# A change to a kernel

A Trainium2 kernel in Tile for eight cores. Each change is traced through the code before it is run; then its result is given, and at the end why.

## The inputs

From the reference program:

~~~python
D_MODEL = 1024
BATCH = 1
SEQ = 1024
DEPTH = 1
CHUNK = 64
Q_BLOCK = 128
MIX_WIDTH = D_MODEL
GLA_WIDTH = MIX_WIDTH // 2
DSA_WIDTH = MIX_WIDTH - GLA_WIDTH
GLA_HEADS = 4
GLA_DV = GLA_WIDTH // GLA_HEADS
GLA_DK = GLA_DV // 2
GLA_QK = GLA_HEADS * GLA_DK
GLA_LOWRANK = 16
GLA_TAU = 16.0
DSA_HEADS = 8
DSA_DH = DSA_WIDTH // DSA_HEADS
IDX_HEADS = 8
IDX_DIM = 64
TOPK_MAX = 256
D_FF = 2816
LN_EPS = 1e-5
RMS_EPS = 1e-6
DEEPNORM_ALPHA = (2.0 * DEPTH) ** 0.25
DEEPNORM_BETA = (8.0 * DEPTH) ** -0.25
IN_SPLITS = (GLA_QK, GLA_QK, GLA_WIDTH, GLA_WIDTH, GLA_LOWRANK,
             DSA_WIDTH, DSA_WIDTH, DSA_WIDTH, IDX_HEADS * IDX_DIM, IDX_DIM, IDX_HEADS)
IN_TOTAL = 2 * GLA_QK + 2 * GLA_WIDTH + GLA_LOWRANK + 3 * DSA_WIDTH + IDX_HEADS * IDX_DIM + IDX_DIM + IDX_HEADS
kernel_name = "hymba_gla_dsa_macaron_deepnorm"
_drawn_inputs = setup_float32
def setup_float32(seed: int = 0) -> dict:
    key = jax.random.key(0)
    ks = jax.random.split(key, 17)
    nrm = lambda k, shape, fan_in, gain=1.0: jax.random.normal(k, shape, jnp.float32) * (gain * fan_in ** -0.5)
    return {
        "x": jax.random.normal(ks[0], (BATCH, SEQ, D_MODEL), jnp.float32),
        "w_in": nrm(ks[1], (DEPTH, D_MODEL, IN_TOTAL), D_MODEL),
        "w_gla_a2": nrm(ks[2], (DEPTH, GLA_LOWRANK, GLA_QK), GLA_LOWRANK),
        "b_gla_a": 0.1 * jax.random.normal(ks[3], (DEPTH, GLA_QK), jnp.float32),
        "gla_norm_g": 1.0 + 0.02 * jax.random.normal(ks[4], (DEPTH, GLA_DV), jnp.float32),
        "w_out": nrm(ks[5], (DEPTH, MIX_WIDTH, D_MODEL), MIX_WIDTH, DEEPNORM_BETA),
        "ffn1_w_gu": nrm(ks[6], (DEPTH, D_MODEL, 2 * D_FF), D_MODEL),
        "ffn1_w_down": nrm(ks[7], (DEPTH, D_FF, D_MODEL), D_FF, DEEPNORM_BETA),
        "ffn2_w_gu": nrm(ks[8], (DEPTH, D_MODEL, 2 * D_FF), D_MODEL),
        "ffn2_w_down": nrm(ks[9], (DEPTH, D_FF, D_MODEL), D_FF, DEEPNORM_BETA),
        "ln1_g": 1.0 + 0.02 * jax.random.normal(ks[10], (DEPTH, D_MODEL), jnp.float32),
        "ln1_b": 0.02 * jax.random.normal(ks[11], (DEPTH, D_MODEL), jnp.float32),
        "ln2_g": 1.0 + 0.02 * jax.random.normal(ks[12], (DEPTH, D_MODEL), jnp.float32),
        "ln2_b": 0.02 * jax.random.normal(ks[13], (DEPTH, D_MODEL), jnp.float32),
        "ln3_g": 1.0 + 0.02 * jax.random.normal(ks[14], (DEPTH, D_MODEL), jnp.float32),
        "ln3_b": 0.02 * jax.random.normal(ks[15], (DEPTH, D_MODEL), jnp.float32),
    }
def setup_float32(seed=0):
    import zlib
    import numpy as np
    out = dict(_drawn_inputs(seed))
    spreads = {}
    factors = {'b_gla_a': 6.666,
     'gla_norm_g': 24.136,
     'ln2_g': 2.863,
     'ln2_b': 2.716,
     'ln3_g': 8.246,
     'ln3_b': 8.229}
    for name, (base, spread) in spreads.items():
        noise = np.random.default_rng([zlib.crc32(name.encode()), seed]).standard_normal(out[name].shape)
        drawn = base * np.exp(spread * noise) if base else spread * noise
        out[name] = __import__('jax').numpy.asarray(drawn.astype(out[name].dtype))
    for name, factor in factors.items():
        out[name] = (out[name] * factor).astype(out[name].dtype)
    return out
def setup_inputs():
    return {k: jnp.asarray(v).astype(jnp.bfloat16) for k, v in setup_float32(0).items()}
~~~

## The kernel

This version passes the check below. Parts that the changes do not touch are left out, as marked.

~~~python
import numpy as np
from concourse import mybir, bass
from concourse.libnrt import PhysicalAddress, get_dma_mask_from_physical, logical_to_physical_core_id
BF = mybir.dt.bfloat16
F16 = mybir.dt.float16
F32 = mybir.dt.float32
ALU = mybir.AluOpType
ACT = mybir.ActivationFunctionType
AX = mybir.AxisListType
ALPHA = 2.0 ** 0.25
LN_EPS = 1e-5
RMS_EPS = 1e-6
GQ, GK, GV, GG, GA = 0, 256, 512, 1024, 1536
DQ, DK, DV, IQ, IK, IW = 1552, 2064, 2576, 3088, 3600, 3664
FF = 2816
HF = FF // 2
CLAMP = 38.0
NBIS = 12
WARM1, WARM1B, WARM2, WARM2B = 9, 2, 7, 4
BIG = 2.0 ** 100
DEPTH = 3
SWAP_EV = (3,)
BLK = ((0, 512), (512, 768), (768, 896), (896, 1024))
PIECES = (slice(0, 512), slice(512, 1024))
LAST = 0.125 / 2 ** (NBIS - 1)
def input_shard_spec():
    return {"x": (None, ("core_a", "core_b"), None)}
def target(arm, r):
    lg = arm.logical - arm.logical % 8 + r
    phys = logical_to_physical_core_id(lg, arm.node_id_4, trn_type="TRN2")
    pa = PhysicalAddress.from_phys(phys, node_id=arm.node_id_4)
    return dict(pid=pa.pnc, routing_id=pa.rid), get_dma_mask_from_physical(int(arm) % 128, phys)
def consts():
    import ml_dtypes
    bf = ml_dtypes.bfloat16
    ident = np.eye(128).astype(bf)
    tri = np.triu(np.ones((128, 128)))
    neg = np.zeros((16, 1024), np.float32)
# ... lines 39 to 41 left out
    for me in range(8):
        for a in range(8):
            for b in range(8):
                pref[me, a * 8 + b] = 1.0 if a < b < me else 0.0
            pref[me, 64 + a] = 1.0 if a < me else 0.0
    return ident, tri.astype(bf), (tri / -16.0).astype(np.float32), neg.astype(bf), pref
def kernel(tc, ins, outs):
    nc = tc.nc
# ... lines 50 to 61 left out
    G = [list(range(8))]
    V, S, T, PL = nc.vector, nc.scalar, nc.tensor, nc.gpsimd
    pid = nc.sync.partition_id()
    h = pid % 2
    hpe = nc.tensor.partition_id() % 2
    with tc.sbuf_pool(name="sb", bufs=1) as P, tc.sbuf_pool(name="wp", bufs=20) as WP, \
            tc.sbuf_pool(name="rot", bufs=2) as RP, \
            tc.manual_schedule(engines={mybir.EngineType.PE, mybir.EngineType.Activation,
                                        mybir.EngineType.DVE, mybir.EngineType.Pool}):
        pr = P.tile([128, 1024], BF, name="pr")
        ik_all = P.tile([128, 8, 128], BF, name="ik_all")
        k_all = P.tile([128, 8, 512], BF, name="k_all")
        v_all = P.tile([128, 8, 512], BF, name="v_all")
        st_all = P.tile([128, 8, 256], BF, name="st_all")
        bl_all = P.tile([128, 8, 2], F32, name="bl_all")
        fin = P.tile([128, 8, 1024], BF, name="fin")
        PL.memset(fin[:, 1:8, :].rearrange("p a b -> p (a b)").bitcast(F32), 0.0)
        wz = RP.tile([128, 512], BF, name="rl", bufs=4)
        V.memset(wz[:].bitcast(F32), 0.0)
        xs = P.tile([128, 2, 1024], BF, name="xs")
        for i in range(2):
            nc.scalar.dma_start(out=xs[:, i, :], in_=x[0, i * 128:i * 128 + 128, :])
        ident = P.tile([128, 128], BF, name="ident")
        nc.scalar.dma_start(out=ident[:], in_=ident_d[:, :])
        lnp = P.tile([32, 128], BF, name="lnp")
        for i, nm in enumerate(["ln1_g", "ln1_b", "ln2_g", "ln2_b"]):
            nc.scalar.dma_start(out=lnp[8 * i:8 * i + 8, :], in_=ins[nm][0].rearrange("(k p) -> k p", p=128))
        chain = []
        hold = []
        def weight_dma(**kw):
            d = nc.sync.dma_start(**kw)
            while hold:
                tc.add_manual_dep(d.ins, hold.pop().ins.name,
                                  mybir.DependencyInfo(mybir.DependencyClass.Sync, mybir.DependencyReason.DATA),
                                  reason="queue hold")
            if len(chain) >= DEPTH:
                tc.add_manual_dep(d.ins, chain[-DEPTH].ins.name,
                                  mybir.DependencyInfo(mybir.DependencyClass.Sync, mybir.DependencyReason.DATA),
                                  reason="queue depth")
            chain.append(d)
        def wtile():
            return WP.tile([128, 8, 256], BF, name="w")
        def load_cols(src, c0, n=256, dst=None, d0=0):
            t = dst if dst is not None else wtile()
            weight_dma(out=t[:, :, d0:d0 + n],
                              in_=src.rearrange("(k p) c -> p k c", p=128)[:, :, bass.ds(c0, n)])
            return t
# ... lines 109 to 115 left out
        def load_rows(src, r0, nblk):
            t = wtile()
            v = t[:].rearrange("p k c -> p (k c)").rearrange("p (b c) -> p b c", c=1024)
            weight_dma(out=v[:, 0:nblk, :],
                              in_=src[bass.ds(r0, nblk * 128), :].rearrange("(b p) c -> p b c", p=128))
            return v
# ... lines 122 to 126 left out
        neg = P.tile([128, 1024], BF, name="neg")
        posm = P.tile([128, 1024], BF, name="posm", tag="b3")
# ... lines 129 to 131 left out
        pref = P.tile([128, 72], F32, name="pref")
        nc.sync.dma_start(out=pref[:], in_=pref_d[bass.ds(pid, 1), :].partition_broadcast(128))
        tri = P.tile([128, 128], BF, name="tri")
        nc.sync.dma_start(out=tri[:], in_=tri_d[:, :])
        cum = P.tile([128, 128], F32, name="cum")
        nc.sync.dma_start(out=cum[:], in_=cum_d[:, :])
        a2 = P.tile([16, 256], BF, name="a2")
        nc.sync.dma_start(out=a2[:], in_=ins["w_gla_a2"][0])
        bgl = P.tile([1, 256], BF, name="bgl")
        nc.sync.dma_start(out=bgl[:], in_=ins["b_gla_a"][0:1, :])
        gng = P.tile([128, 128], BF, name="gng")
        nc.sync.dma_start(out=gng[:], in_=ins["gla_norm_g"][0:1, :].partition_broadcast(128))
        def bc_row(nm, tag, eng=nc.scalar):
            t = P.tile([128, 1024], BF, name=nm + "b", tag=tag)
            eng.dma_start(out=t[:], in_=ins[nm][0:1, :].partition_broadcast(128))
            return t
        xo = P.tile([128, 1024], BF, name="xo", tag="b4")
        nc.sync.dma_start(out=xo[:], in_=x[0, bass.ds(h * 128, 128), :])
        gb1, bb1 = bc_row("ln1_g", "gb", nc.sync), bc_row("ln1_b", "bb", nc.sync)
        wi = wtile()
        for src, n, d in ((IK, 64, 0), (IK, 72, 64), (GA, 16, 136)):
# ... lines 153 to 156 left out
        c004 = P.tile([128, 1], F32, name="c004")
        V.memset(c004[:], 0.004)
        c80 = P.tile([128, 1], F32, name="c80")
        V.memset(c80[:], 80.0)
        stepc = P.tile([128, NBIS, 2], F32, name="stepc")
# ... lines 162 to 166 left out
        ones = P.tile([1, 128], BF, name="ones")
        V.memset(ones[:], 1.0)
        epsl = P.tile([128, 1], F32, name="epsl")
        V.memset(epsl[:], LN_EPS)
        epsl2 = P.tile([128, 1], F32, name="epsl2")
        V.memset(epsl2[:], LN_EPS / ALPHA ** 2)
        mhalf = P.tile([128, 4], F32, name="mhalf")
        V.memset(mhalf[:], -0.5)
        def ln_stats(st, nm, split=True, eps=None):
            mv = P.tile([128, 3], F32, name="mv" + nm)
            V.bn_aggr(mv[:, 0:2], st[:])
            if split:
                V.tensor_scalar(mv[:, 2:3], mv[:, 0:1], -1.0, None, op0=ALU.mult)
            r = P.tile([128, 2], F32, name="rstd" + nm)
            S.activation(r[:, 0:1], mv[:, 1:2], ACT.Ln, bias=(eps or epsl)[:])
            S.activation(r[:, 0:1], r[:, 0:1], ACT.Exp, scale=-0.5)
            if split:
                S.activation(r[:, 1:2], r[:, 0:1], ACT.Copy, scale=mv[:, 2:3])
            return mv, r
        def layer_z(st, halves, nm, z, split, eps=None):
            mv, r = ln_stats(st, nm, split, eps)
            for i in range(2):
                zi = z[:, i * 512:(i + 1) * 512]
                if i and split:
                    S.activation(zi, halves[i], ACT.Identity, scale=r[:, 0:1], bias=r[:, 1:2])
                else:
                    V.tensor_scalar(zi, halves[i], mv[:, 0:1], r[:, 0:1], op0=ALU.subtract, op1=ALU.mult)
        def to_T(PP, z, gb, dst, groups):
            for eng, ks in groups:
                ps = PP.tile([128, 8, 128], BF, name="tr")
                for k in ks:
                    T.transpose(ps[:, k, :], z[:, k * 128:(k + 1) * 128], ident[:])
                for k in ks:
                    gs, bs = gb[:, k:k + 1], gb[:, 8 + k:9 + k]
                    if eng is S:
                        S.activation(dst[:, k, :], ps[:, k, :], ACT.Identity, scale=gs, bias=bs)
                    else:
                        V.tensor_scalar(dst[:, k, :], ps[:, k, :], gs, bs, op0=ALU.mult, op1=ALU.add)
        cc_cm = tc.collective(replica_groups=G, shared_outs=[pr[:], ik_all[:], k_all[:], v_all[:], st_all[:], bl_all[:], fin[:]],
                               sems=21)
        with cc_cm as cc:
            s_ik, s_k, s_v, s_st = cc.sems[0:4]
            s_pr = cc.sems[4:6]
            s_fin = [cc.sems[6:13], cc.sems[13:20]]
            s_bl = cc.sems[20]
            with tc.psum_pool(name="ps1", bufs=2) as PP:
                count = [0]
                def mm():
                    count[0] += 1
                    return PP.tile([128, 512], F32, name="mm", bufs=6)
                def warm(n):
                    ps = mm()
                    for _ in range(n):
                        T.matmul(ps[:], ident[:], wsrc, start=True, stop=True)
                ps0 = mm()
                for _ in range(8):
                    T.matmul(ps0[:], wz[:, 0:128], wz[:], start=True, stop=True)
                xT = P.tile([128, 8, 256], BF, name="xT", tag="xT")
                for tk in range(2):
                    ps = PP.tile([128, 8, 128], BF, name="tr")
                    for k in range(8):
                        T.transpose(ps[:, k, :], xs[:, tk, k * 128:(k + 1) * 128], ident[:])
                    V.tensor_copy(xT[:, :, tk * 128:(tk + 1) * 128], ps[:])
                hT = P.tile([128, 11, 256], BF, name="hT", tag="hT")
                for j0 in range(0, 11, 2):
                    js = [j for j in (j0, j0 + 1) if j < 11]
                    pss = {j: mm() for j in js}
                    for half in range(2):
                        for j in js:
                            if j < 10:
                                wt = (g1, u1)[half][j // 2]
                                c0 = (j % 2) * 128
                            else:
                                wt = last1
                                c0 = half * 128
# ... lines 242 to 244 left out
                    for j in js:
                        sg = RP.tile([128, 256], BF, name="sg")
                        S.activation(sg[:], pss[j][:, 0:256], ACT.Silu)
                        V.tensor_tensor(hT[:, j, :], sg[:], pss[j][:, 256:512], op=ALU.mult)
                psl = PP.tile([128, 32], BF, name="psl", tag="tr")
                T.transpose(psl[:], lnp[:], ident[0:32, 0:32])
                lnT = P.tile([128, 32], F32, name="lnT")
                V.tensor_copy(lnT[:], psl[:])
                snd = P.tile([128, 1024], BF, name="snd", tag="b1")
                v1 = P.tile([128, 1024], F32, name="v1", tag="fA")
                pre = P.tile([128, 1024], F32, name="pre", tag="fB")
                S.preload_act_table_set("natural_log_exp_and_others")
                bn1 = P.tile([128, 4, 6], F32, name="bn1")
                PL.tensor_scalar(pre[:], xo[:], ALPHA, None, op0=ALU.mult)
                PL.tensor_scalar(posm[:], neg[:], -1.0, None, op0=ALU.mult)
                off = 128 - hpe * 128
                psp = [mm() for _ in range(2)]
                for k in range(11):
                    for nb in range(2):
                        T.matmul(psp[nb][:], hT[:, k, bass.ds(off, 128)], d1[k][:, nb * 512:(nb + 1) * 512],
                                 start=(k == 0), stop=(k == 10))
                for nb in range(2):
                    sl = slice(nb * 512, (nb + 1) * 512)
                    S.activation(snd[:, sl], psp[nb][:], ACT.Copy)
                    for arm in tc.SwitchCoreId([mybir.EngineType.Pool]):
                        r = arm.logical % 8
                        tg, m = target(arm, r ^ 1)
                        cc.remote_dma(pr[:, sl], snd[:, sl], remote_sem=s_pr[nb], dma_engine_mask=m, **tg)
                        cc.wait_inc(s_pr[nb], bin(m).count("1"), acquire=[pr[:, sl]])
                off = hpe * 128
                for i, (a, b) in enumerate(BLK):
                    ps = mm()
                    for k in range(11):
                        T.matmul(ps[:, 0:b - a], hT[:, k, bass.ds(off, 128)], d1[k][:, a:b],
                                 start=(k == 0), stop=(k == 10))
                        if k == 9:
                            T.matmul(ps[:, 0:b - a], ident[:], pr[:, a:b], start=False, stop=False)
                    V.scalar_tensor_tensor(v1[:, a:b], ps[:, 0:b - a], 0.5, pre[:, a:b], op0=ALU.mult, op1=ALU.add)
                    V.bn_stats(bn1[:, i, :], v1[:, a:b])
                z1 = P.tile([128, 1024], BF, name="z1", tag="b2")
                warm(WARM1)
                layer_z(bn1, [v1[:, 0:512], v1[:, 512:1024]], "1", z1, False)
                y1T = P.tile([128, 8, 128], BF, name="y1T", tag="yT")
                to_T(PP, z1, lnT[:, 0:16], y1T, ((S, range(4)), (V, range(4, 8))))
                warm(WARM1B)
                def projT(ps, wt, c0, m=128, o=0):
                    for k in range(8):
                        T.matmul(ps[0:m, o:o + 128], wt[:, k, c0:c0 + m], y1T[:, k, :], start=(k == 0), stop=(k == 7))
                def projN(ps, w2):
                    for i, wt in enumerate(w2):
                        for k in range(8):
                            T.matmul(ps[:, i * 256:(i + 1) * 256], y1T[:, k, :], wt[:, k, :],
                                     start=(k == 0), stop=(k == 7))
                ikT = P.tile([128, 128], BF, name="ikT")
# ... lines 299 to 311 left out
                inc = cc.remote_dma_broadcast_einops(ik_all[:], ikT[:], remote_sem=s_ik, repeat="R p f -> S p R f")
                cc.wait_inc(s_ik, inc, acquire=[ik_all[:]])
                dqT = P.tile([128, 4, 2, 128], BF, name="dqT")
                PL.memset(dqT[:].rearrange("p a e b -> p (a e b)").bitcast(F32), 0.0)
                ay1 = P.tile([128, 1024], BF, name="ay1")
                PL.tensor_tensor(ay1[:], z1[:], gb1[:], op=ALU.mult)
                PL.tensor_tensor(ay1[:], ay1[:], bb1[:], op=ALU.add)
                iqT = P.tile([128, 4, 128], BF, name="iqT")
# ... lines 320 to 323 left out
                iw = P.tile([128, 8], F32, name="iw")
# ... lines 325 to 328 left out
                dg = P.tile([128, 8, 128], BF, name="dg", tag="b5")
                for hh in range(8):
                    V.tensor_scalar(dg[:, hh, :], ident[:], iw[:, hh:hh + 1], None, op0=ALU.mult)
                sc = [mm() for _ in range(2)]
                def score_raw(hh, nb):
                    hp = slice((hh % 2) * 64, (hh % 2) * 64 + 64)
                    ps = mm()
                    T.matmul(ps[:], iqT[hp, hh // 2, :], ik_all[hp, nb * 4:nb * 4 + 4, :], start=True, stop=True)
                    return ps
                sm = P.tile([128, 1024], F32, name="sm", tag="fA")
                junk = P.tile([128, 1024], F32, name="junk", tag="fB")
                mxx = P.tile([128, 2], F32, name="mxx")
                mnn = P.tile([128, 2], F32, name="mnn")
                scl = P.tile([128, 1], F32, name="scl")
                mid = P.tile([128, 1], F32, name="mid")
                def minmax(nb):
                    sl = slice(nb * 512, (nb + 1) * 512)
                    V.tensor_tensor_reduce(sm[:, sl], sc[nb][:], neg[:, sl], 1.0 / 0.49,
                                           mxx[:, 0:1] if nb else -3e38, op0=ALU.add, op1=ALU.max,
                                           accum_out=mxx[:, nb:nb + 1])
                    V.tensor_tensor_reduce(junk[:, sl], sc[nb][:], posm[:, sl], -1.0 / 0.49,
                                           mnn[:, 0:1] if nb else -3e38, op0=ALU.add, op1=ALU.max,
                                           accum_out=mnn[:, nb:nb + 1])
# ... lines 352 to 355 left out
                for i, (hh, nb) in enumerate(order):
# ... lines 357 to 360 left out
                    rl = RP.tile([128, 512], BF, name="rl", bufs=4)
# ... lines 362 to 372 left out
                s16 = P.tile([128, 1024], F16, name="s16")
# ... lines 374 to 376 left out
                jk16 = P.tile([128, 1024], F16, name="jk16", tag="b4")
                tcur = P.tile([128, NBIS + 1], F32, name="tcur")
                tpm = P.tile([128, NBIS, 2], F32, name="tpm")
                acc = P.tile([128, NBIS], F32, name="acc")
                V.memset(tcur[:, 0:1], 0.25)
                def bisect(i):
                    V.tensor_scalar(jk16[:], s16[:], tcur[:, i:i + 1], -255.5, op0=ALU.is_ge, op1=ALU.add,
                                    accum_out=acc[:, i:i + 1])
                    V.tensor_scalar(tpm[:, i, :], stepc[:, i, :], tcur[:, i:i + 1], None, op0=ALU.add)
                    V.scalar_tensor_tensor(tcur[:, i + 1:i + 2], acc[:, i:i + 1], tpm[:, i, 0:1], tpm[:, i, 1:2],
                                           op0=ALU.min, op1=ALU.max)
                for i in range(NBIS):
                    bisect(i)
                lohi = P.tile([128, 2], F32, name="lohi")
                V.tensor_scalar(lohi[:, 0:1], tcur[:, NBIS:NBIS + 1], -LAST, 1e-4, op0=ALU.add, op1=ALU.max)
                V.tensor_scalar(lohi[:, 1:2], tcur[:, NBIS:NBIS + 1], LAST, None, op0=ALU.add)
                af = P.tile([128, NBIS], F32, name="af")
                need = P.tile([128, 1], F32, name="need")
                V.tensor_scalar(af[:], acc[:], 0.0, -2000.0, op0=ALU.is_ge, op1=ALU.mult)
                nlo = P.tile([128, 1024], BF, name="nlo", tag="b1")
                nhi = P.tile([128, 1024], BF, name="nhi", tag="b2")
# ... lines 398 to 402 left out
                sb = P.tile([128, 1024], BF, name="sb")
                V.scalar_tensor_tensor(sb[:], junk[:], need[:], nhi[:], op0=ALU.is_gt, op1=ALU.mult)
                V.tensor_tensor(sb[:], sb[:], nlo[:], op=ALU.min)
                kv = P.tile([128, 1024], BF, name="kv")
# ... lines 407 to 410 left out
                inc = cc.remote_dma_broadcast_einops(k_all[:], kv[:, 0:512], remote_sem=s_k, repeat="R p f -> S p R f")
                cc.wait_inc(s_k, inc, acquire=[k_all[:]])
                gaT = P.tile([16, 128], BF, name="gaT")
                ps = mm()
                projT(ps, wi, 136, 16)
                S.activation(gaT[:], ps[0:16, 0:128], ACT.Copy)
                gqk = P.tile([128, 4, 128], BF, name="gqk")
# ... lines 418 to 425 left out
                xa = P.tile([128, 256], F32, name="xa")
                ab = P.tile([128, 256], F32, name="ab")
# ... lines 428 to 431 left out
                la = P.tile([128, 256], F32, name="la")
                PL.tensor_tensor(la[:], xa[:], ab[:], op=ALU.add)
                S.activation(gqk[:, 0:2, :].rearrange("p a b -> p (a b)"), ps[:, 0:256], ACT.Copy)
                S.activation(gqk[:, 2:4, :].rearrange("p a b -> p (a b)"), ps[:, 256:512], ACT.Copy, scale=0.125)
                gkT, gqT = gqk[:, 0:2, :], gqk[:, 2:4, :]
                ps = mm()
                projN(ps, gvw)
                gv = P.tile([128, 512], BF, name="gv")
                S.activation(gv[:], ps[:], ACT.Copy)
                ps = mm()
                projN(ps, dvw)
                psb = mm()
                for p in range(2):
                    T.matmul(psb[:, p * 128:(p + 1) * 128], la[:, p * 128:(p + 1) * 128], cum[:], start=True, stop=True)
                bT = P.tile([128, 2, 128], F32, name="bT")
                S.activation(bT[:], psb[:, 0:256].rearrange("p (a b) -> p a b", a=2), ACT.Copy)
                stt = P.tile([128, 256], BF, name="stt")
                bls = P.tile([128, 2], F32, name="bls")
                eq = P.tile([128, 2, 128], F32, name="eq")
                ek = P.tile([128, 2, 128], F32, name="ek")
                ekd = P.tile([128, 2, 128], BF, name="ekd")
                eqd = P.tile([128, 2, 128], BF, name="eqd")
                kd = P.tile([128, 2, 128], BF, name="kd")
                qd = P.tile([128, 2, 128], BF, name="qd")
                ke = P.tile([128, 2, 128], BF, name="ke")
                qe = P.tile([128, 2, 128], BF, name="qe")
                for p in range(2):
                    S.activation(ekd[:, p, :], bT[:, p, :], ACT.Exp, scale=-1.0, bias=bT[:, p, 127:128])
                hold.append(PL.tensor_copy(bls[:], bT[:, :, 127]))
                g2.append(load_cols(gu2, 0))
                inc = cc.remote_dma_broadcast_einops(bl_all[:], bls[:], remote_sem=s_bl, repeat="R p f -> S p R f")
                cc.wait_inc(s_bl, inc, acquire=[bl_all[:]])
                PL.tensor_tensor(kd[:], gkT, ekd[:], op=ALU.mult)
                S.activation(kv[:, 512:1024], ps[:], ACT.Copy)
                S.activation(eqd[:], bT[:], ACT.Exp)
                PL.tensor_tensor(qd[:], gqT, eqd[:], op=ALU.mult)
                ps = mm()
                for b in range(4):
                    projT(ps, dqw[b // 2], (b % 2) * 128, 128, b * 128)
                psk = PP.tile([128, 2, 128], BF, name="psk", tag="tr")
                for p in range(2):
                    T.transpose(psk[:, p, :], kd[:, p, :], ident[:])
                kdt = P.tile([128, 2, 128], BF, name="kdt")
                S.activation(kdt[:], psk[:], ACT.Copy)
                for e in range(2):
                    hp = slice(e * 64, e * 64 + 64)
                    S.activation(dqT[hp, :, e, :], ps[hp, :].rearrange("p (a b) -> p a b", a=4), ACT.Copy)
                pss = mm()
                for hh in range(4):
                    T.matmul(pss[:, hh * 128:(hh + 1) * 128], kdt[:, hh // 2, :], gv[:, hh * 128:(hh + 1) * 128],
                             start=True, stop=True)
                for e in range(2):
                    hp = slice(e * 64, e * 64 + 64)
                    last = S.activation(stt[hp, :].rearrange("p (a b) -> p a b", a=2),
                                        pss[hp, :].rearrange("p (a e b) -> p a e b", a=2, e=2)[:, :, e, :], ACT.Copy)
                bla = P.tile([128, 2, 8], F32, name="bla")
                PL.tensor_copy(bla[:], bl_all[:].rearrange("p r t -> p t r"))
                Em = P.tile([128, 2, 8, 8], F32, name="Em")
                Es = P.tile([128, 2, 8], F32, name="Es")
                for p in range(2):
                    PL.tensor_tensor(Em[:, p], bla[:, p].unsqueeze(1).to_broadcast([128, 8, 8]),
                                     pref[:, 0:64].rearrange("p (a b) -> p a b", a=8), op=ALU.mult)
                inc = cc.remote_dma_broadcast_einops(st_all[:], stt[:], remote_sem=s_st, repeat="R p f -> S p R f")
                cc.wait_inc(s_st, inc, acquire=[st_all[:]])
                inc = cc.remote_dma_broadcast_einops(v_all[:], kv[:, 512:1024], remote_sem=s_v,
                                                      repeat="R p f -> S p R f")
                cc.wait_inc(s_v, inc, acquire=[v_all[:]])
                for w in (4, 2, 1):
                    PL.tensor_tensor(Em[:, :, :, 0:w], Em[:, :, :, 0:w], Em[:, :, :, w:2 * w], op=ALU.add)
                S.activation(Es[:], Em[:, :, :, 0], ACT.Exp)
                hold.append(PL.tensor_tensor(Es[:], Es[:], pref[:, 64:72].unsqueeze(1).to_broadcast([128, 2, 8]), op=ALU.mult))
                for j in range(11):
                    if j:
                        g2.append(load_cols(gu2, j * 256))
                    u2.append(load_cols(gu2, FF + j * 256))
                    if j == 2:
                        gb2, bb2 = bc_row("ln2_g", "gb", nc.sync), bc_row("ln2_b", "bb", nc.sync)
                d2 = []
                for j in range(11):
                    v = load_rows(dn2, j * 256, 2)
                    d2 += [v[:, i, :] for i in range(2)]
                for p in range(2):
                    PL.tensor_scalar(eq[:, p, :], bT[:, p, :], bT[:, p, 63:64], CLAMP, op0=ALU.subtract, op1=ALU.min)
                for p in range(2):
                    PL.tensor_scalar(ek[:, p, :], bT[:, p, :], bT[:, p, 63:64], -CLAMP, op0=ALU.subtract, op1=ALU.max)
                ps = mm()
                projN(ps, ggw)
                gg = P.tile([128, 512], BF, name="gg")
                egg = P.tile([128, 512], F32, name="egg")
                qw = P.tile([128, 8, 2, 128], BF, name="qw", tag="xT")
                def qws(r, pool=False):
                    for p in range(2):
                        if pool:
                            PL.tensor_scalar(qw[:, r, p, :], qd[:, p, :], Es[:, p, r:r + 1], None, op0=ALU.mult)
                        else:
                            S.activation(qw[:, r, p, :], qd[:, p, :], ACT.Copy, scale=Es[:, p, r:r + 1])
                qws(0)
                qws(1)
                S.activation(gg[:], ps[:], ACT.Copy)
                S.activation(egg[:], ps[:], ACT.Relu, bias=c80[:])
                S.activation(eq[:], eq[:], ACT.Exp)
                S.activation(ek[:], ek[:], ACT.Exp, scale=-1.0)
                PL.tensor_tensor(qe[:], gqT, eq[:], op=ALU.mult)
                PL.tensor_tensor(ke[:], gkT, ek[:], op=ALU.mult)
                qws(6, True)
                qws(2)
                qws(3)
                S.activation(egg[:], egg[:], ACT.Exp, scale=-1.0, bias=c80[:])
                wps = PP.tile([128, 512], F32, name="mm", bufs=6)
                for i in range(10):
                    T.matmul(wps[:], ident[:], wsrc if i < 2 else gg[:], start=True, stop=True)
                psA = [PP.tile([128, 512], F32, name="psA", tag="tr") for _ in range(2)]
                for hh in range(4):
                    hp = slice((hh % 2) * 64, (hh % 2) * 64 + 64)
                    T.matmul(psA[hh % 2][:, (hh // 2) * 128:(hh // 2) * 128 + 128], ke[hp, hh // 2, :],
                             qe[hp, hh // 2, :], start=True, stop=True)
                AT = P.tile([128, 4, 128], BF, name="AT")
                for e in range(2):
                    S.activation(AT[:, 2 * e:2 * e + 2, :].rearrange("p a b -> p (a b)"), psA[e][:, 0:256], ACT.Copy)
                PL.tensor_tensor(AT[:], AT[:], tri[:].unsqueeze(1).to_broadcast([128, 4, 128]), op=ALU.mult)
                for r in range(4, 6):
                    qws(r)
                S.activation(egg[:], egg[:], ACT.Ln, bias=1.0)
                S.activation(egg[:], egg[:], ACT.Exp, scale=-1.0)
                PL.tensor_tensor(egg[:], egg[:], gg[:], op=ALU.mult)
                PL.tensor_tensor(egg[:].rearrange("p (h v) -> p h v", h=4), egg[:].rearrange("p (h v) -> p h v", h=4),
                                 gng[:].unsqueeze(1).to_broadcast([128, 4, 128]), op=ALU.mult)
                ss = P.tile([128, 4], F32, name="ss")
                sq = P.tile([128, 128], F32, name="sq", tag="eq")
                og = P.tile([128, 4, 128], F32, name="og")
                oc = P.tile([128, 1024], BF, name="oc", tag="b3")
            with tc.psum_pool(name="ps2", bufs=2, reuse_waits="tile") as PP:
                pouts = [None, None]
                rs = P.tile([128, 8], F32, name="rs")
                mx8 = P.tile([128, 8], F32, name="mx8")
                sum8 = P.tile([128, 8], F32, name="sum8")
                pls, pbs, pts, trs = {}, {}, {}, {}
                def logits(hh):
                    bk = hh // 2
                    pl = PP.tile([128, 1024], F32, name="big")
                    for nb in range(2):
                        T.matmul(pl[:, nb * 512:(nb + 1) * 512], dqT[:, bk, hh % 2, :],
                                 k_all[:, nb * 4:nb * 4 + 4, bk * 128:(bk + 1) * 128], start=True, stop=True)
                    pls[hh] = pl
                gls = {}
                def gla_pe(e, pp=(0, 1)):
                    if 0 in pp:
                        gls[e] = PP.tile([128, 2, 128], F32, name="gl", tag="po" if e else "gl", bufs=1)
                    ps = gls[e]
                    hp = slice(e * 64, e * 64 + 64)
                    for p in pp:
                        for r in range(7):
                            T.matmul(ps[:, p, :], qw[hp, r, p, :], st_all[hp, r, p * 128:p * 128 + 128],
                                     start=(r == 0), stop=False)
                        T.matmul(ps[:, p, :], AT[:, 2 * e + p, :], gv[:, (2 * p + e) * 128:(2 * p + e + 1) * 128],
                                 start=False, stop=True)
                def gla_act(e):
                    S.activation(og[:, e::2, :], gls[e][:], ACT.Copy)
                    for p in range(2):
                        S.activation(sq[:], gls[e][:, p, :], ACT.Square, accum_out=ss[:, 2 * p + e:2 * p + e + 1])
                def gla_norm():
                    PL.tensor_tensor(og[:].rearrange("p h v -> p (h v)"), og[:].rearrange("p h v -> p (h v)"), egg[:],
                                     op=ALU.mult)
                    PL.tensor_scalar(ss[:], ss[:], 1.0 / 128, RMS_EPS, op0=ALU.mult, op1=ALU.add)
                    PL.tensor_tensor(ss[:], ss[:], mhalf[:], op=ALU.pow)
                    PL.tensor_tensor(oc[:, 0:512].rearrange("p (h v) -> p h v", h=4), og[:],
                                     ss[:].unsqueeze(2).to_broadcast([128, 4, 128]), op=ALU.mult)
                logits(0)
                logits(1)
                wps = PP.tile([128, 512], F32, name="wps", tag="tr", bufs=1)
# ... lines 602 to 606 left out
                def oc_T(k0, n, tag, on_act=False):
                    ps = PP.tile([128, n, 128], BF, name="oct", tag=tag, bufs=2 if tag == "big" else 1)
                    for k in range(n):
                        T.transpose(ps[:, k, :], oc[:, (k0 + k) * 128:(k0 + k + 1) * 128], ident[:])
                    def ev():
                        if on_act:
                            S.activation(oT[:, k0:k0 + n, :], ps[:, 0:n, :], ACT.Copy, scale=1.0 / ALPHA)
                        else:
                            V.tensor_scalar(oT[:, k0:k0 + n, :], ps[:, 0:n, :], 1.0 / ALPHA, None, op0=ALU.mult)
                    return ev
                def outproj(k, qs=(0, 1)):
                    for q in qs:
                        T.matmul(pouts[q][:], oT[:, k, :], wo[k][:, q * 512:(q + 1) * 512], start=False, stop=(k == 7))
                def resid(q):
                    T.matmul(pouts[q][:], ident[:], ay1[:, q * 512:(q + 1) * 512], start=True, stop=False)
                def normalise(a, n):
                    src = po[:, a:a + n, :] if a < 6 else po2[:, a - 6:a - 6 + n, :]
                    V.tensor_tensor(oc[:, 512 + 64 * a:512 + 64 * (a + n)].rearrange("p (h d) -> p h d", h=n), src,
                                    rs[:, a:a + n].unsqueeze(2).to_broadcast([128, n, 64]), op=ALU.mult)
                lms = {}
                def ttr(st):
                    lm = P.tile([128, 1024], F32, name="lm", tag=("fB", "fA", "hT")[st % 3])
                    V.tensor_tensor_reduce(lm[:], pls[st][:], sb[:], -0.125, 3e38, op0=ALU.add, op1=ALU.min,
                                           accum_out=mx8[:, st:st + 1])
                    lms[st] = lm
                def expo(st):
                    pb = RP.tile([128, 1024], BF, name="pb")
                    S.activation(pb[:], lms[st][:], ACT.Exp, scale=-1.0, bias=mx8[:, st:st + 1],
                                 accum_out=sum8[:, st:st + 1])
                    pbs[st] = pb
                def trans(a):
                    pt = PP.tile([128, 8, 128], BF, name="pt", tag="big" if a >= 6 else "tr", bufs=2 if a >= 6 else 1)
                    for k in range(8):
                        T.transpose(pt[:, k, :], pbs[a][:, k * 128:(k + 1) * 128], ident[:])
                    trs[a] = pt
                def evac(b):
                    pv = RP.tile([128, 8, 128], BF, name="pts")
                    if b in SWAP_EV:
                        S.activation(pv[:], trs[b][:], ACT.Copy)
                    else:
                        V.tensor_copy(pv[:], trs[b][:])
                    trs[b] = pv
                def pv_mm(b):
                    dst = po[:, b, :] if b < 6 else po2[:, b - 6, :]
                    for k in range(8):
                        T.matmul(dst, trs[b][:, k, :], v_all[:, k, b * 64:b * 64 + 64],
                                 start=(k == 0), stop=(k == 7))
                for st in range(8):
                    ttr(st)
                    if st == 1:
                        gla_act(1)
                        gla_norm()
                        oT = P.tile([128, 8, 128], BF, name="oT", tag="b5")
                        po = PP.tile([128, 6, 64], F32, name="po", bufs=1)
# ... lines 661 to 675 left out
                    if st == 4:
                        pouts[0] = PP.tile([128, 512], F32, name="po0", tag="gl", bufs=1)
# ... lines 678 to 681 left out
                    if st == 2:
                        pouts[1] = PP.tile([128, 512], F32, name="px", bufs=1)
# ... lines 684 to 687 left out
                po2 = PP.tile([128, 2, 64], F32, name="po2", tag="tr", bufs=1)
# ... lines 689 to 704 left out
                bn2 = P.tile([128, 2, 6], F32, name="bn2")
                for nb in range(2):
                    for k in (5, 6, 7):
                        outproj(k, (nb,))
                    V.bn_stats(bn2[:, nb, :], pouts[nb][:])
                z2 = P.tile([128, 1024], BF, name="z2", tag="b1")
                warmps = PP.tile([128, 512], F32, name="wps", tag="tr", bufs=1)
                for _ in range(WARM2):
                    T.matmul(warmps[:], ident[:], wsrc, start=True, stop=True)
                layer_z(bn2, [pouts[0][:], pouts[1][:]], "2", z2, True, epsl2)
            with tc.psum_pool(name="ps3", bufs=2, reuse_waits="tile") as PP:
                def mm():
                    return PP.tile([128, 512], F32, name="mm3", bufs=6)
                y2T = P.tile([128, 8, 128], BF, name="y2T", tag="yT")
                ps = mm()
                to_T(PP, z2, lnT[:, 16:32], y2T, ((V, range(5)), (S, range(5, 8))))
                for _ in range(WARM2B):
                    T.matmul(ps[:], ident[:], wsrc, start=True, stop=True)
                S.preload_act_table_set("silu_and_others")
                ay2 = P.tile([128, 1024], F32, name="ay2", tag="fB")
                PL.tensor_tensor(ay2[:], z2[:], gb2[:], op=ALU.mult)
                PL.tensor_tensor(ay2[:], ay2[:], bb2[:], op=ALU.add)
                PL.tensor_scalar(ay2[:], ay2[:], ALPHA, None, op0=ALU.mult)
                pid2 = nc.partition_id([mybir.EngineType.SP, mybir.EngineType.Activation])
                hT2 = P.tile([128, 22, 128], BF, name="hT2", tag="hT")
                for j in range(22):
                    ps = mm()
                    for half in range(2):
                        wt = (g2, u2)[half][j // 2]
                        c0 = (j % 2) * 128
                        for k in range(8):
                            T.matmul(ps[:, half * 128:half * 128 + 128], wt[:, k, c0:c0 + 128], y2T[:, k, :],
                                     start=(k == 0), stop=(k == 7))
                    sg = RP.tile([128, 256], BF, name="sg")
                    S.activation(sg[:, 0:128], ps[:, 0:128], ACT.Silu)
                    V.tensor_tensor(hT2[:, j, :], sg[:, 0:128], ps[:, 128:256], op=ALU.mult)
                S.preload_act_table_set("natural_log_exp_and_others")
                gb3, bb3 = bc_row("ln3_g", "gb", nc.scalar), bc_row("ln3_b", "bb", nc.scalar)
                v3 = P.tile([128, 1024], F32, name="v3", tag="fA")
                bn3 = P.tile([128, 4, 6], F32, name="bn3")
                for i, (a, b) in enumerate(BLK):
                    ps = mm()
                    for k in range(22):
                        T.matmul(ps[:, 0:b - a], hT2[:, k, :], d2[k][:, a:b], start=(k == 0), stop=(k == 21))
                    V.scalar_tensor_tensor(v3[:, a:b], ps[:, 0:b - a], 0.5, ay2[:, a:b], op0=ALU.mult, op1=ALU.add)
                    V.bn_stats(bn3[:, i, :], v3[:, a:b])
                z3 = P.tile([128, 1024], BF, name="z3", tag="b2")
                mv, rr = ln_stats(bn3, "3")
                V.tensor_scalar(z3[:, 0:512], v3[:, 0:512], mv[:, 0:1], rr[:, 0:1], op0=ALU.subtract, op1=ALU.mult)
                S.activation(z3[:, 512:1024], v3[:, 512:1024], ACT.Identity, scale=rr[:, 0:1], bias=rr[:, 1:2])
                for nb, sl in enumerate(PIECES):
                    V.tensor_tensor(z3[:, sl], z3[:, sl], gb3[:, sl], op=ALU.mult)
                    V.tensor_tensor(fin[:, 0, sl], z3[:, sl], bb3[:, sl], op=ALU.add)
                    for arm in tc.SwitchCoreId([mybir.EngineType.Pool]):
                        r = arm.logical % 8
                        if r:
                            tg, m = target(arm, 0)
                            cc.remote_dma(fin[:, r, sl], fin[:, 0, sl], remote_sem=s_fin[nb][r - 1],
                                          dma_engine_mask=m, **tg)
                        else:
                            for q in range(1, 8):
                                n = bin(target(arm, q)[1]).count("1")
                                cc.wait_inc(s_fin[nb][q - 1], n, acquire=[fin[:, q, sl]])
        with tc.If(pid2 == 0):
            for sl in PIECES:
                for r in (1, 0, 3, 2, 5, 4, 7, 6):
                    (nc.sync if r % 2 else nc.scalar).dma_start(out=out[0, r * 128:(r + 1) * 128, sl], in_=fin[:, r, sl])
~~~

## The check

Each version is built for the chip and then run in the instruction-level simulator with its race detector on. The run must end, and the outputs must be finite and agree with the reference within bounds. A version can fail by a data race, a semaphore race, a deadlock, NaN or inf, wrong values, a read of memory that it has not written, or a refusal by the build. The simulator fills memory that was never written with NaN and refuses most reads of bytes that still belong to an earlier tile. Tile gives a tile its slot at its first write; tiles of one tag take their slots in the order in which the code first writes them, while other ready work may be reordered; a deadlock over slots is found when the kernel is built. The race detector takes semaphore waits and drains, with what follows from them, as order. Queue order serves between TensorE's matmuls and transposes, except in the row-tile case below; on another engine it does not order a compute instruction's write after an earlier compute instruction's read, whatever the distance. It also counts as data races, when nothing orders them, two engines on one PSUM bank and 32-partition quadrant, reads included; two matmuls from different row tiles of one tiling mode into one bank and quadrant; and two Pool instructions in which different Q7 cores both read or both write the same 16 partitions, the cores being counted from each operand's start partition. A wait on an engine's compute instruction covers its earlier compute instructions. Most reads of SBUF or PSUM bytes last written under another tensor's name are refused, padding included.

## Change 1, to the kernel above

~~~diff
--- before.py
+++ after.py
@@ -21,7 +21,8 @@
 DEPTH = 3
 SWAP_EV = (3,)
 BLK = ((0, 512), (512, 768), (768, 896), (896, 1024))
-PIECES = (slice(0, 512), slice(512, 1024))
+PIECES = (((slice(0, 1024), 0),), ((slice(0, 512), 1), (slice(512, 1024), 2)))
+DBLK = ((4, 4), (2, 2, 2, 1, 1))
 LAST = 0.125 / 2 ** (NBIS - 1)
 def input_shard_spec():
     return {"x": (None, ("core_a", "core_b"), None)}
@@ -203,12 +204,12 @@
                     else:
                         V.tensor_scalar(dst[:, k, :], ps[:, k, :], gs, bs, op0=ALU.mult, op1=ALU.add)
         cc_cm = tc.collective(replica_groups=G, shared_outs=[pr[:], ik_all[:], k_all[:], v_all[:], st_all[:], bl_all[:], fin[:]],
-                               sems=21)
+                               sems=28)
         with cc_cm as cc:
             s_ik, s_k, s_v, s_st = cc.sems[0:4]
             s_pr = cc.sems[4:6]
-            s_fin = [cc.sems[6:13], cc.sems[13:20]]
-            s_bl = cc.sems[20]
+            s_fin = [cc.sems[6:13], cc.sems[13:20], cc.sems[20:27]]
+            s_bl = cc.sems[27]
             with tc.psum_pool(name="ps1", bufs=2) as PP:
                 count = [0]
                 def mm():
@@ -504,8 +505,6 @@
                     if j:
                         g2.append(load_cols(gu2, j * 256))
                     u2.append(load_cols(gu2, FF + j * 256))
-                    if j == 2:
-                        gb2, bb2 = bc_row("ln2_g", "gb", nc.sync), bc_row("ln2_b", "bb", nc.sync)
                 d2 = []
                 for j in range(11):
                     v = load_rows(dn2, j * 256, 2)
@@ -721,10 +720,6 @@
                 for _ in range(WARM2B):
                     T.matmul(ps[:], ident[:], wsrc, start=True, stop=True)
                 S.preload_act_table_set("silu_and_others")
-                ay2 = P.tile([128, 1024], F32, name="ay2", tag="fB")
-                PL.tensor_tensor(ay2[:], z2[:], gb2[:], op=ALU.mult)
-                PL.tensor_tensor(ay2[:], ay2[:], bb2[:], op=ALU.add)
-                PL.tensor_scalar(ay2[:], ay2[:], ALPHA, None, op0=ALU.mult)
                 pid2 = nc.partition_id([mybir.EngineType.SP, mybir.EngineType.Activation])
                 hT2 = P.tile([128, 22, 128], BF, name="hT2", tag="hT")
                 for j in range(22):
@@ -740,32 +735,81 @@
                     V.tensor_tensor(hT2[:, j, :], sg[:, 0:128], ps[:, 128:256], op=ALU.mult)
                 S.preload_act_table_set("natural_log_exp_and_others")
                 gb3, bb3 = bc_row("ln3_g", "gb", nc.scalar), bc_row("ln3_b", "bb", nc.scalar)
-                v3 = P.tile([128, 1024], F32, name="v3", tag="fA")
-                bn3 = P.tile([128, 4, 6], F32, name="bn3")
-                for i, (a, b) in enumerate(BLK):
+                uT = P.tile([128, 2, 8, 64], BF, name="uT", tag="b3")
+                bn3 = P.tile([128, 5, 6], F32, name="bn3")
+                z3 = P.tile([128, 1024], BF, name="z3", tag="b2")
+                mv = P.tile([128, 3], F32, name="mv3")
+                rr = P.tile([128, 2], F32, name="rstd3")
+                psX, psD = {}, {}
+                def hsl(t):
+                    return slice(t * 64, t * 64 + 64)
+                def down(t, i):
+                    d0, n = sum(DBLK[t][:i]), DBLK[t][i]
                     ps = mm()
-                    for k in range(22):
-                        T.matmul(ps[:, 0:b - a], hT2[:, k, :], d2[k][:, a:b], start=(k == 0), stop=(k == 21))
-                    V.scalar_tensor_tensor(v3[:, a:b], ps[:, 0:b - a], 0.5, ay2[:, a:b], op0=ALU.mult, op1=ALU.add)
-                    V.bn_stats(bn3[:, i, :], v3[:, a:b])
-                z3 = P.tile([128, 1024], BF, name="z3", tag="b2")
-                mv, rr = ln_stats(bn3, "3")
-                V.tensor_scalar(z3[:, 0:512], v3[:, 0:512], mv[:, 0:1], rr[:, 0:1], op0=ALU.subtract, op1=ALU.mult)
-                S.activation(z3[:, 512:1024], v3[:, 512:1024], ACT.Identity, scale=rr[:, 0:1], bias=rr[:, 1:2])
-                for nb, sl in enumerate(PIECES):
-                    V.tensor_tensor(z3[:, sl], z3[:, sl], gb3[:, sl], op=ALU.mult)
-                    V.tensor_tensor(fin[:, 0, sl], z3[:, sl], bb3[:, sl], op=ALU.add)
-                    for arm in tc.SwitchCoreId([mybir.EngineType.Pool]):
-                        r = arm.logical % 8
-                        if r:
-                            tg, m = target(arm, 0)
-                            cc.remote_dma(fin[:, r, sl], fin[:, 0, sl], remote_sem=s_fin[nb][r - 1],
-                                          dma_engine_mask=m, **tg)
-                        else:
-                            for q in range(1, 8):
-                                n = bin(target(arm, q)[1]).count("1")
-                                cc.wait_inc(s_fin[nb][q - 1], n, acquire=[fin[:, q, sl]])
+                    pv = ps[:, 0:n * 64].rearrange("p (a b) -> p a b", b=64)
+                    for d in range(n):
+                        for k in range(22):
+                            T.matmul(pv[:, d, :], d2[k][:, (d0 + d) * 128:(d0 + d + 1) * 128], hT2[:, k, hsl(t)],
+                                     start=(k == 0), stop=(k == 21))
+                    psD[t, i] = pv
+                def add(t, i):
+                    d0, n = sum(DBLK[t][:i]), DBLK[t][i]
+                    V.scalar_tensor_tensor(uT[:, t, d0:d0 + n, :], psD[t, i], 0.5 / ALPHA, y2T[:, d0:d0 + n, hsl(t)],
+                                           op0=ALU.mult, op1=ALU.add)
+                def turn(t, i):
+                    d0, n = sum(DBLK[t][:i]), DBLK[t][i]
+                    hs = hsl(t)
+                    if d0 % 4 == 0:
+                        psX[t, d0 // 4] = PP.tile([128, 4, 128], BF, name="psX", tag="tr")
+                    ps = psX[t, d0 // 4]
+                    for d in range(d0, d0 + n):
+                        T.transpose(ps[hs, d % 4, :], uT[:, t, d, :], ident[:])
+                    V.bn_stats(bn3[hs, i, :], ps[hs, d0 % 4:d0 % 4 + n, :].rearrange("p a b -> p (a b)"))
+                def last_norm(t):
+                    hs = hsl(t)
+                    V.bn_aggr(mv[hs, 0:2], bn3[hs, 0:len(DBLK[t]), :])
+                    V.tensor_scalar(mv[hs, 2:3], mv[hs, 0:1], -1.0, None, op0=ALU.mult)
+                    S.activation(rr[hs, 0:1], mv[hs, 1:2], ACT.Ln, bias=epsl2[hs, :])
+                    S.activation(rr[hs, 0:1], rr[hs, 0:1], ACT.Exp, scale=-0.5)
+                    S.activation(rr[hs, 1:2], rr[hs, 0:1], ACT.Copy, scale=mv[hs, 2:3])
+                    V.tensor_scalar(z3[hs, 0:512], psX[t, 0][hs].rearrange("p a b -> p (a b)"), mv[hs, 0:1],
+                                    rr[hs, 0:1], op0=ALU.subtract, op1=ALU.mult)
+                    S.activation(z3[hs, 512:1024], psX[t, 1][hs].rearrange("p a b -> p (a b)"), ACT.Identity,
+                                 scale=rr[hs, 0:1], bias=rr[hs, 1:2])
+                    for sl, sems in PIECES[t]:
+                        for c in range(sl.start, sl.stop, 512):
+                            cl = slice(c, c + 512)
+                            V.tensor_tensor(z3[hs, cl], z3[hs, cl], gb3[hs, cl], op=ALU.mult)
+                            V.tensor_tensor(fin[hs, 0, cl], z3[hs, cl], bb3[hs, cl], op=ALU.add)
+                        for arm in tc.SwitchCoreId([mybir.EngineType.Pool]):
+                            r = arm.logical % 8
+                            if r:
+                                tg, m = target(arm, 0)
+                                cc.remote_dma(fin[hs, r, sl], fin[hs, 0, sl], remote_sem=s_fin[sems][r - 1],
+                                              dma_engine_mask=m, **tg)
+                            else:
+                                for q in range(1, 8):
+                                    n = bin(target(arm, q)[1]).count("1")
+                                    cc.wait_inc(s_fin[sems][q - 1], n, acquire=[fin[hs, q, sl]])
+                down(0, 0)
+                add(0, 0)
+                down(0, 1)
+                add(0, 1)
+                turn(0, 0)
+                down(1, 0)
+                turn(0, 1)
+                last_norm(0)
+                for r in range(8):
+                    nc.sync.dma_start(out=out[0, r * 128:r * 128 + 64, :], in_=fin[0:64, r, :])
+                add(1, 0)
+                for i in range(1, len(DBLK[1])):
+                    down(1, i)
+                    add(1, i)
+                    turn(1, i - 1)
+                turn(1, len(DBLK[1]) - 1)
+                last_norm(1)
         with tc.If(pid2 == 0):
-            for sl in PIECES:
+            for sl, _ in PIECES[1]:
                 for r in (1, 0, 3, 2, 5, 4, 7, 6):
-                    (nc.sync if r % 2 else nc.scalar).dma_start(out=out[0, r * 128:(r + 1) * 128, sl], in_=fin[:, r, sl])
+                    (nc.sync if r % 2 else nc.scalar).dma_start(out=out[0, r * 128 + 64:(r + 1) * 128, sl],
+                                                                in_=fin[64:128, r, sl])
~~~

### Trace

1. Hunks in order.
- `PIECES` becomes per-token-half lists of (column slice, semaphore set); `DBLK` gives feature-block counts (4,4) and (2,2,2,1,1).
- `sems=28`; `s_fin` has three sets of seven; `s_bl` moves to index 27.
- `gb2, bb2` loads go (tags `gb`, `bb`); `ay2` and its three Pool operations go (tag `fB`).
- The down projection is computed transposed, in two token halves: `uT` (tag `b3`), `bn3` [128,5,6], `psX` on PSUM tag `tr`, `psD` on tag `mm3`, `mv`, `rr`, `z3`, sends of `fin[hs, ...]`.
- Eight `nc.sync` stores of rows 0 to 63 of each block are added outside the `If`; the guarded stores keep rows 64 to 127.

2. Semaphores. 4 + 2 + 21 + 1 = 28. `cc.sems[6:13]`, `[13:20]`, `[20:27]` and 27 are disjoint. `PIECES[0]` uses set 0 for 1024 columns; `PIECES[1]` uses sets 1 and 2. Sender r increments `s_fin[sems][r - 1]`, and core 0 waits on `[q - 1]`, each once, with the mask's bit count. No semaphore of `s_fin` serves two transfers, so no wait on one can be met by another increment.

3. Removed residual. Old: v3 = 0.5·ff + ALPHA·y2 with `LN_EPS`. New: `0.5 / ALPHA` times ff plus `y2T`, which is v3/ALPHA. Normalisation is unchanged if epsilon is divided by ALPHA²; `V.memset(epsl2[:], LN_EPS / ALPHA ** 2)` does that, and `bias=epsl2[hs, :]` uses it. Does `y2T` hold the affine result? `to_T(PP, z2, lnT[:, 16:32], ...)` scales by column k and adds column 8+k; `lnp` rows 16 to 31 are ln2_g and ln2_b. So it does. All printed uses of `gb2`, `bb2`, `ay2` are gone. `gb3` takes slot `gb` after `gb1`, last read by Pool for `ay1`.

4. `down(0,0)`: d0=0, n=4. Output `pv[:, d, :]` is [128,64], from stationary `d2[k][:, d*128:...]` [128,128] and moving `hT2[:, k, 0:64]`: features on partitions, tokens on the free axis. 256 fp32 is 1 KiB, inside one bank. Does d=1's `start` damage d=0? Groups run one after another, 22 matmuls each; by the Trainium skill's PSUM page `first_mm` clears bits and not data, so the finished columns survive. `down(1,4)`: d0=7, n=1, columns 896 to 1024, the end of `d2[k]`.

5. `add`: PSUM [128,n,64] with `y2T[:, d0:d0+n, hsl(t)]` of the same shape; one PSUM input, legal for Vector. `uT` is 2·8·64·2 = 2048 bytes, the size of `posm` and `oc` on `b3`. `oc`'s last readers are the PE transposes before output projection, ahead of everything here in dataflow, so the slot comes free.

6. `turn`: input `uT[:, t, d, :]` [128,64], identity [128,128], output [64,128] bf16 at partitions 0 or 64. The `psl` transpose has the same relation ([32,128] in, 32×32 identity, [128,32] out). The output's start partition gives column tile 0 or 64; K is 128 in both, so no different row tiles meet. Unit-step pairs of bf16 start on 4-byte boundaries (each row 256 bytes), so every element lands at its own address.

7. `psX` slots. `tr` has 2 buffers, `mm3` has 6: eight banks in all. First writes: two `to_T` tiles, psX[0,0], psX[0,1], psX[1,0] (in `turn(1,0)`), psX[1,1] (in `turn(1,2)`, d0=4). Can psX[1,0] wait for ever? It needs a free slot, for instance that of psX[0,0], whose readers are `bn_stats` and the `z3[hs, 0:512]` operation in `last_norm(0)`. PE has issued `down(1,0)`, `turn(0,1)`, `down(1,1)` before it. Vector's path to that last reader is add(0,0), add(0,1), two bn_stats, aggregation, ScalarE Ln and Exp; none needs `turn(1,0)`. The cycle is absent. `down(1,0)`'s bank is held until `add(1,0)`, but at most two or three of six are live.

8. Could PE write a bank being read? `turn(1,0)` fills d 0,1 of psX[1,0], Vector takes statistics, then `turn(1,1)` writes d 2,3 in the same bank. This is one tile, where Tile serialises two engines on a bank. In `last_norm`, Vector reads psX[t,0] and ScalarE reads psX[t,1]: different banks. No conflict remains here.

9. Written bytes. `psX[1, ...]` is written only at partitions 64 to 127 and read only at `[hs]`. `bn3[0:64, 0:2]` is all that t=0 writes and all it aggregates; t=1 writes and reads five groups. Group sizes 256,256,256,128,128 are unequal, as in the old 512,256,128,128; the statistics carry their counts in that form. `rr[hs, 1:2]` is written before `bias=rr[hs, 1:2]`. bn_stats inputs reach at most 512 elements.

10. Tokens and features: `psX[t, j][token, d % 4, :]` flattens to features 512j upward, matching `z3` halves. Partition 64+p is token 64+p; the guarded store writes rows `r * 128 + 64` from `fin[64:128]`. The halves join without overlap.

11. Data movement. V writes `fin[0:64, 0]` before Pool sends it; core 0's `acquire=[fin[hs, q, sl]]` precedes the SP stores. Writing `fin[64:128, 0]` for t=1 touches other partitions than stores still reading 0 to 63. On core 0 Pool waits for senders, which depend on nothing later from core 0.

12. The unguarded store: every core runs `nc.sync.dma_start(out=out[0, r * 128:r * 128 + 64, :], ...)`. On cores 1 to 7, `fin[:, 1:8]` holds zeros from the opening `PL.memset`, so the read is of written bytes. Is `out` one buffer for all cores? If so, zeros would race with core 0's rows. The printed code shows full-size `out` and a guard on core 0, consistent with either a private copy per core, of which core 0's counts, or a shared one. The Trainium skill does not say. A private tensor per core is the plainer reading of `ins, outs`; the question stays partly open.

13. Precision: `uT` and `y2T` are bf16, adding two roundings near 2^-9 before normalisation. `z3` was already rounded to bf16 before the gain, so the error grows modestly, perhaps twofold in that part. The accumulation of matmuls remains fp32.

14. Weighing. Slots, banks, semaphores, scaling and indices hold. The riskiest new access is the unguarded store; its source is closed by `PL.memset(fin[:, 1:8, :]...)` and the acquire, while its destination rests on per-core outputs. Second is bf16 residual error. The forecast is a pass; a failure would most likely show as a race or wrong values on `out`.

Verdict before the run: it passes the check (chance of passing: 77 in 100).

### Result

The version passed the check.

## Why change 1 passed

A near version deadlocked:

~~~text
concourse.bass_interp.DeadlockException: Deadlock detected!
Tile psX_4292 (needed by I-4458, InstMatmult from kernel.py::751) is waiting for a slot of tag 'tr' of pool 'ps3' (bufs=2); all of that tag's slots are held by psX_4104, psX_4291.
If the tiles on a line above must be live at the same time, raise bufs= for their tag or give some of them another tag.
Core 0, ins I-4459, InstMatmult from kernel.py::751 deadlocked waiting for instruction I-4458, InstMatmult from kernel.py::751 to start in instruction I-4459
Core 0, ins I-4460, InstBNStats from kernel.py::752 deadlocked waiting for instruction I-4458, InstMatmult from kernel.py::751 to complete in instruction I-4460
[cut]
~~~

From that version to this one (the hunks that bear on the fault; one other is left out):

~~~diff
--- before.py
+++ after.py
@@ -737,35 +737,35 @@
                 gb3, bb3 = bc_row("ln3_g", "gb", nc.scalar), bc_row("ln3_b", "bb", nc.scalar)
                 uT = P.tile([128, 2, 8, 64], BF, name="uT", tag="b3")
-                bn3 = P.tile([128, 4, 6], F32, name="bn3")
+                bn3 = P.tile([128, 5, 6], F32, name="bn3")
                 z3 = P.tile([128, 1024], BF, name="z3", tag="b2")
                 mv = P.tile([128, 3], F32, name="mv3")
                 rr = P.tile([128, 2], F32, name="rstd3")
-                def finish(t):
-                    hs = slice(t * 64, t * 64 + 64)
-                    ts = slice(t * 64, t * 64 + 64)
-                    psX = [PP.tile([128, 4, 128], BF, name="psX", tag="tr") for _ in range(2)]
-                    pend = []
-                    def turn(i, d0, n):
-                        b = d0 // 4
-                        for d in range(d0, d0 + n):
-                            T.transpose(psX[b][hs, d % 4, :], uT[:, t, d, :], ident[:])
-                        V.bn_stats(bn3[hs, i, :], psX[b][hs, d0 % 4:d0 % 4 + n, :].rearrange("p a b -> p (a b)"))
-                    d0 = 0
-                    for i, n in enumerate(DBLK[t]):
-                        ps = mm()
-                        pv = ps[:, 0:n * 64].rearrange("p (a b) -> p a b", b=64)
-                        for d in range(n):
-                            for k in range(22):
-                                T.matmul(pv[:, d, :], d2[k][:, (d0 + d) * 128:(d0 + d + 1) * 128], hT2[:, k, ts],
-                                         start=(k == 0), stop=(k == 21))
-                        V.scalar_tensor_tensor(uT[:, t, d0:d0 + n, :], pv, 0.5 / ALPHA, y2T[:, d0:d0 + n, ts],
-                                               op0=ALU.mult, op1=ALU.add)
-                        for a in pend:
-                            turn(*a)
-                        pend = [(i, d0, n)]
-                        d0 += n
-                    yield
-                    for a in pend:
-                        turn(*a)
+                psX, psD = {}, {}
+                def hsl(t):
+                    return slice(t * 64, t * 64 + 64)
+                def down(t, i):
+                    d0, n = sum(DBLK[t][:i]), DBLK[t][i]
+                    ps = mm()
+                    pv = ps[:, 0:n * 64].rearrange("p (a b) -> p a b", b=64)
+                    for d in range(n):
+                        for k in range(22):
+                            T.matmul(pv[:, d, :], d2[k][:, (d0 + d) * 128:(d0 + d + 1) * 128], hT2[:, k, hsl(t)],
+                                     start=(k == 0), stop=(k == 21))
+                    psD[t, i] = pv
+                def add(t, i):
+                    d0, n = sum(DBLK[t][:i]), DBLK[t][i]
+                    V.scalar_tensor_tensor(uT[:, t, d0:d0 + n, :], psD[t, i], 0.5 / ALPHA, y2T[:, d0:d0 + n, hsl(t)],
+                                           op0=ALU.mult, op1=ALU.add)
+                def turn(t, i):
+                    d0, n = sum(DBLK[t][:i]), DBLK[t][i]
+                    hs = hsl(t)
+                    if d0 % 4 == 0:
+                        psX[t, d0 // 4] = PP.tile([128, 4, 128], BF, name="psX", tag="tr")
+                    ps = psX[t, d0 // 4]
+                    for d in range(d0, d0 + n):
+                        T.transpose(ps[hs, d % 4, :], uT[:, t, d, :], ident[:])
+                    V.bn_stats(bn3[hs, i, :], ps[hs, d0 % 4:d0 % 4 + n, :].rearrange("p a b -> p (a b)"))
+                def last_norm(t):
+                    hs = hsl(t)
                     V.bn_aggr(mv[hs, 0:2], bn3[hs, 0:len(DBLK[t]), :])
                     V.tensor_scalar(mv[hs, 2:3], mv[hs, 0:1], -1.0, None, op0=ALU.mult)
@@ -773,7 +773,7 @@
                     S.activation(rr[hs, 0:1], rr[hs, 0:1], ACT.Exp, scale=-0.5)
                     S.activation(rr[hs, 1:2], rr[hs, 0:1], ACT.Copy, scale=mv[hs, 2:3])
-                    V.tensor_scalar(z3[hs, 0:512], psX[0][hs].rearrange("p a b -> p (a b)"), mv[hs, 0:1], rr[hs, 0:1],
-                                    op0=ALU.subtract, op1=ALU.mult)
-                    S.activation(z3[hs, 512:1024], psX[1][hs].rearrange("p a b -> p (a b)"), ACT.Identity,
+                    V.tensor_scalar(z3[hs, 0:512], psX[t, 0][hs].rearrange("p a b -> p (a b)"), mv[hs, 0:1],
+                                    rr[hs, 0:1], op0=ALU.subtract, op1=ALU.mult)
+                    S.activation(z3[hs, 512:1024], psX[t, 1][hs].rearrange("p a b -> p (a b)"), ACT.Identity,
                                  scale=rr[hs, 0:1], bias=rr[hs, 1:2])
                     for sl, sems in PIECES[t]:
@@ -792,13 +792,21 @@
                                     n = bin(target(arm, q)[1]).count("1")
                                     cc.wait_inc(s_fin[sems][q - 1], n, acquire=[fin[hs, q, sl]])
-                ga, gb = finish(0), finish(1)
-                next(ga)
-                next(gb, None)
-                for _ in ga:
-                    pass
-                for r in (0, 1, 2, 3, 4, 5, 6, 7):
+                down(0, 0)
+                add(0, 0)
+                down(0, 1)
+                add(0, 1)
+                turn(0, 0)
+                down(1, 0)
+                turn(0, 1)
+                last_norm(0)
+                for r in range(8):
                     nc.sync.dma_start(out=out[0, r * 128:r * 128 + 64, :], in_=fin[0:64, r, :])
-                for _ in gb:
-                    pass
+                add(1, 0)
+                for i in range(1, len(DBLK[1])):
+                    down(1, i)
+                    add(1, i)
+                    turn(1, i - 1)
+                turn(1, len(DBLK[1]) - 1)
+                last_norm(1)
         with tc.If(pid2 == 0):
             for sl, _ in PIECES[1]:
~~~

The tightest place is tag `tr` of pool `ps3`, with two slots. Four `psX` tiles pass through them, and each half's two stay live until `last_norm(t)` reads them into `z3`. The third tile, `psX[1, 0]`, must therefore be first written only after code whose completion frees `psX[0, 0]` or `psX[0, 1]`.

The order of the calls keeps this: `turn(0, 1)` and `last_norm(0)` stand before the loop that calls `turn(1, i - 1)`. The line `if d0 % 4 == 0:` only moves the tile() call, which by itself gives no slot. Before the first write of `psX[1, 0]`, PE has already issued `turn(0, 0)` and `turn(0, 1)`. Vector's route to the last reader of `psX[0, 0]` needs nothing later from PE.

In the near version `next(gb, None)` ran before the `for _ in ga:` remainder. The `DBLK[1]` of that version is not printed; the four groups of its `bn3`, and the two transposes before the statistics instruction in the message, fit (4, 2, 1, 1). `finish(1)` turns every block but the last before its `yield`, so the first writes of both its `psX` tiles came there. `finish(0)` still owed its second `turn`. Its first tile kept its slot, because it is read into `z3` only after that owed turn. The message fits: a `psX` waits for `tr` while psX_4104 and psX_4291 hold both slots. One list makes the two tiles of a half, so the neighbouring numbers 4291 and 4292 are half 1's pair, and 4104 is half 0's first tile. The deciding rule, slots at first write in code order, comes from the stated check; the message names the waiting tile and the two holders.

On a chip. No chip run of this version is shown, and a pass in the simulator leaves that open.

The trace in hindsight. The forecast was right. Step 7 decided it: it followed Vector's path from both `add` calls to the `z3` read and found no need for `turn(1,0)`. Its tile order and two-slot count recount correctly, though it did not separately follow psX[1,1], whose slot is freed by ScalarE's `z3[hs, 512:1024]` read in the same `last_norm(0)`.

Recounted: 28 semaphores, 2048 bytes of `uT`, 256 fp32 per four-block output, and block 4 starting at 7. One sentence of step 11 is false: Pool on core 0 does not wait for the senders. `cc.wait_inc` here only declares the counts and holds no engine; the later stores that read the buffers in `acquire` wait. The verdict does not turn on it.

Step 12 rested on a guess that `out` is private to each core; the pass shows no race reported there. Step 13's precision doubt is settled for these inputs only. Step 14 ranked the store above the slots, although the near version broke on slots.

To carry over. When two halves of a loop are interleaved over a pool tag with few slots, list the tiles in order of first write and check that the path to each slot's last reader, on every engine it passes, needs neither the waiting write nor anything queued behind it.
